# A change to a kernel

A Trainium2 kernel in raw Bass. Each change is traced through the code before it is run; then its result is given, and at the end why.

## The inputs

From the reference program:

~~~python
D_MODEL = 1024
BATCH = 1
SEQ = 256
DEPTH = 2
N_MIXERS = 2
N_RWKV_LAYERS = (DEPTH + 1) // 2
N_DSA_LAYERS = DEPTH // 2
N_META = 16
D_FF = 2816
NORM_EPS = 1e-6
HEAD_DIM = 64
ROPE_DIM = HEAD_DIM // 4
ROPE_THETA = 500000.0
RWKV_HEADS = D_MODEL // HEAD_DIM
D_DECAY_LORA = 64
D_AAA_LORA = 64
D_GATE_LORA = 160
RWKV_LN_EPS = 64e-5
ATT_HEADS = D_MODEL // HEAD_DIM
ATT_KV_HEADS = 4
ATT_GROUP = ATT_HEADS // ATT_KV_HEADS
IDX_HEADS = 8
IDX_DIM = 64
TOPK_MAX = 256
Q_BLOCK = 128
ATT_Q_W = ATT_HEADS * HEAD_DIM
ATT_KV_W = ATT_KV_HEADS * HEAD_DIM
IDX_Q_W = IDX_HEADS * IDX_DIM
ATT_SPLITS = (ATT_Q_W, ATT_Q_W + ATT_KV_W, ATT_Q_W + 2 * ATT_KV_W,
              ATT_Q_W + 2 * ATT_KV_W + IDX_Q_W, ATT_Q_W + 2 * ATT_KV_W + IDX_Q_W + IDX_DIM)
ATT_IN_W = ATT_Q_W + 2 * ATT_KV_W + IDX_Q_W + IDX_DIM + IDX_HEADS
DEPTH_2 = 1
HEAD_DIM_A = 64
N_HEADS_A = 8
WIDTH_A = N_HEADS_A * HEAD_DIM_A
DILATED_BRANCHES = ((128, 1), (512, 4), (2048, 16))
N_HEADS_B = 8
def setup_inputs(seed=0):
    out = dict(first_inputs(seed))
    for name, value in second_inputs(seed + 1).items():
        if name != "x":
            out[name + "_2"] = value
    return out
def setup_inputs(seed=0):
    import zlib
    import numpy as np
    out = dict(_drawn_inputs(seed))
    spreads = {}
    factors = {'rk_w1': 3.436,
     'rk_w2': 3.603,
     'rk_k_k': 3.227,
     'rk_lnx_g': 2.735,
     'at_q_g': 8.0,
     'at_k_g': 8.0,
     'norm_mix_g_2': 3.861,
     'qnorm_a_g_2': 8.0,
     'knorm_a_g_2': 7.873,
     'cq_norm_g_2': 8.0,
     'ckv_norm_g_2': 7.044,
     'qnorm_b_g_2': 8.0,
     'knorm_b_g_2': 8.0,
     'norm_ffn_g_2': 4.856}
    for name, (base, spread) in spreads.items():
        noise = np.random.default_rng([zlib.crc32(name.encode()), seed]).standard_normal(out[name].shape)
        drawn = base * np.exp(spread * noise) if base else spread * noise
        out[name] = __import__('jax').numpy.asarray(drawn.astype(out[name].dtype))
    for name, factor in factors.items():
        out[name] = (out[name] * factor).astype(out[name].dtype)
    return out
~~~

## The kernel

This version passes the check below. Parts that the changes do not touch are left out, as marked.

~~~python
import math
from contextlib import ExitStack, contextmanager
import numpy as np
import concourse.bass as bass
from concourse import mybir
F32 = mybir.dt.float32
F32R = mybir.dt.float32r
I32 = mybir.dt.int32
ALU = mybir.AluOpType
ACT = mybir.ActivationFunctionType
AX = mybir.AxisListType
D = 1024
KC = D // 128
META = 16
SEQ = 256
T = META + SEQ
FF = 2816
FC = FF // 128
# ... lines 19 to 23 left out
TOPK = 64
BLK = 96
CH = 32
NCH = 9
NB = 3
TP = NB * BLK
NEG = -1.0e30
CAP = 3.0e38
TAKEN = -3.4e38
STAGES = [
    ("f0_in", 22, 22, 2048), ("f0_dn", 16, 8, 1408),
    ("rk_k", 4, 4, 2048), ("lora_wa", 1, 1, 1024), ("rk_r", 4, 4, 2048), ("wa2", 1, 8, 1024),
    ("lora_g", 1, 1, 1280), ("rk_v", 4, 4, 2048),
    ("g2", 1, 4, 2048), ("rk_o", 4, 4, 2048),
    ("f1_in", 22, 22, 2048), ("f1_dn", 16, 8, 1408),
    ("f2_in", 22, 22, 2048), ("f2_dn", 16, 8, 1408),
    ("at_tail", 1, 1, 1024), ("at_qi", 2, 2, 2048), ("at_k", 1, 1, 2048), ("at_q", 4, 4, 2048),
# ... lines 41 to 47 stand in the diff
_u = _g = 0
for _name, _n, _m, _w in STAGES:
    U0[_name], G0[_name], UN[_name], GN[_name], UW[_name] = _u, _g, _n, _m, _w
    _u += _n
    _g += _m
UNITS = _u
RAW = 4
SPL = 2
def halves(w):
    cut = 1024 if w > 1024 else w // 2
    return (slice(0, cut), slice(cut, w))
VEC = {}
_c = 0
for _name, _n in [("norm_g", 48), ("rk_mix", 48), ("w0", 8), ("a0", 8), ("k_k", 8), ("k_a", 8),
                  ("r_k", 8), ("lnx_g", 8), ("lnx_b", 8), ("norm_mix", 8), ("norm_ffn", 8),
                  ("cq_g", 6), ("ckv_g", 2), ("q_g", 1), ("k_g", 1), ("qa_g", 1), ("ka_g", 1),
                  ("qb_n", 1), ("qb_r", 1), ("kb_n", 1), ("kb_r", 1)]:
# ... lines 65 to 71 left out
def shape_constants():
# ... lines 73 to 77 left out
    c["sel"] = np.zeros((128, 88), np.float32)
    c["sel"][np.arange(128), 30 + half] = 1.0
    for g, hd in enumerate(ROPE_ORDER):
        c["sel"][32 * g:32 * g + 32, 60 + hd] = 1.0
# ... lines 82 to 127 left out
    heads = np.repeat(np.arange(16), 64)
    rope = [4 * (g // 4) + ROPE_ORDER[g % 4] for g in np.repeat(np.arange(8), 32)]
    c["spread"] = (np.arange(16)[:, None] == np.concatenate([heads, rope])[None, :]).astype(np.float32)
# ... lines 131 to 143 left out
class Link:
# ... lines 145 to 157 left out
    def loop(self, times, per):
        first = self.n
        with self.eng.Fori(0, times) as i:
            self.i, self.per = i, per
            yield i
            assert self.n - first == per, f"steps {self.n - first}, not {per}"
# ... lines 164 to 178 left out
SPLITS = [("f0", 8), ("m0", 8), ("m1", 8), ("m2", 8), ("m3", 8), ("m4", 8), ("m5", 8), ("ro", 8),
          ("f1", 8), ("f2", 8), ("at", 8), ("f3", 8), ("b", 8), ("cq", 3), ("ckv", 1), ("ff", 8)]
X0, XM0 = {}, {}
_x = _m = 0
for _name, _n in SPLITS:
    X0[_name], XM0[_name] = _x, _m
# ... lines 185 to 192 left out
def build(nc, t):
    ctx = ExitStack()
    with ctx:
        used = [0]
        class Region:
            def __init__(self, start):
                self.here = start
            def __call__(self, name, shape, dtype=F32):
                size = 4 * int(np.prod(shape[1:]))
                x = nc.alloc_sbuf_tensor_at(name, shape, dtype, offset=self.here)
                self.here += (size + 31) // 32 * 32
                used[0] = max(used[0], self.here)
                return x
        def sem(name):
            return ctx.enter_context(nc.semaphore(name))
        keep = Region((nc.sbuf_base + 63) // 32 * 32)
        keep_at = keep.here
# ... lines 210 to 216 left out
        sel = keep("sel", [128, 88])
# ... lines 218 to 221 left out
        arena = keep.here
        xr = Region(arena)
# ... lines 224 to 226 left out
        after_x0 = xr.here
        xh[1] = xr("xh1", [128, KC, T], F32R)
        xl[1] = xr("xl1", [128, KC, T], F32R)
        after_x1 = xr.here
        ff = Region(after_x0)
# ... lines 232 to 235 left out
        ff = Region(after_x0)
# ... lines 237 to 241 left out
        rk = Region(after_x1)
        hn = rk("hn", [128, KC, T])
        xx = rk("xx", [128, KC, T])
        in_x2 = Region(rk.here)
        xh.append(in_x2("xh2", [128, KC, T], F32R))
        xl.append(in_x2("xl2", [128, KC, T], F32R))
        AR = Region(after_x0)("AR", [128, KC, NB, 2, BLK])
        after_ar = after_x0 + 4 * 2 * KC * TP
        r2 = Region(after_ar)
# ... lines 251 to 253 left out
        rk.here = gam_at = r2.here
        R_ = rk("R_", [128, KC, TP])
        A_ = rk("A_", [128, KC, TP])
        Gam = Region(gam_at)("Gam", [128, KC, NCH, HD])
        lh_at = rk.here
# ... lines 259 to 262 left out
        lh_end = rk.here
# ... lines 264 to 268 left out
        bv_at = rk.here
        BV = rk("BV", [128, KC, 2, TP])
        B_, V_ = BV[:, :, 0, :], BV[:, :, 1, :]
        in_x3 = Region(bv_at)
        xh.append(in_x3("xh3", [128, KC, T], F32R))
        xl.append(in_x3("xl3", [128, KC, T], F32R))
        GG = Region(bv_at)("GG", [128, KC, NCH, HD])
        w_at = rk.here
        W_ = rk("W_", [128, KC, TP])
        bonus = Region(w_at)("bonus", [128, KC, T])
        early = Region(w_at)
# ... lines 280 to 282 left out
        assert w_at >= after_x0 + 4 * (2 * FC * T + 4 * T) and early.here <= rk.here
        in_x0 = Region(arena)
        in_x0("gn_squares", [128, KC, TP])
        kden = in_x0("kden", [128, T])
        knorm = Region(lh_at)("knorm", [128, T])
        at_top = Region(rk.here)
# ... lines 289 to 291 left out
        low_, mid, top, in_lh = Region(arena), Region(after_ar), Region(rk.here), Region(lh_at)
# ... lines 293 to 296 left out
        for p, (k_at, m_at, x_at, l_at) in enumerate(((low_,) * 4, (mid,) * 4, (mid,) * 4, (mid, in_lh, top, in_lh))):
            tok4.append(Region(four[p])(f"tok{p}", [BLK, 2, NB, 5, HD]))
            kb.append(k_at(f"kb{p}", [BLK, 2, NB, 2 * BLK]))
            mrb.append(m_at(f"mrb{p}", [BLK, 2, NB * BLK]))
            uz.append(Region(x_at.here)(f"uz{p}", [BLK, 2, NB, 2 * HD]))
# ... lines 302 to 307 left out
        in_low = Region(arena)
        S_ = [in_low(f"S{e}", [128, KC, HD]) for e in range(2)]
        assert low_.here <= after_x0 and mid.here <= gam_at and in_lh.here <= lh_end
        ds_ = Region(after_x1)
# ... lines 312 to 338 left out
        b2 = Region(after_x1)
# ... lines 340 to 343 left out
        rings = b2.here
        craw = b2("craw", [128, 2, 2, SEQ])
        squares = Region(rings)("squares", [128, 8, SEQ])
        b2.here = rings + 4 * 8 * SEQ
# ... lines 348 to 350 left out
        lgb = Region(b2.here)("lgb", [128, 2, 2, SEQ])
        ksq = b2("ksq", [128, 4, SEQ])
        krot = b2("krot", [128, SEQ])
        qn = b2("qn", [128, 4, SEQ])
        qr = b2("qr", [128, 2, SEQ])
# ... lines 356 to 361 left out
        prb = Region(b2.here)("prb", [128, 2, 2, SEQ])
        bt = [b2(f"bt{n}", [128, 2, SEQ]) for n in range(2)]
        cvr = b2("cvr", [128, SEQ])
        ccol = b2("ccol", [128, 2, 4])
        ccol2 = b2("ccol2", [128, 2, 4])
        fq = b2("fq", [128, 2, 8])
        fneg = b2("fneg", [128, 2, 8])
        gqk = b2("gqk", [128, 1])
        rcol_c = b2("rcol_c", [128, 2, 4])
        rcol_b = b2("rcol_b", [128, 2, 4])
        bmin = b2("bmin", [128, 32])
        bbias = b2("bbias", [128, 32])
        bsum = b2("bsum", [128, 32])
        binv = b2("binv", [128, 32])
        tb = Region(max(b2.here, after_x0 + 4 * (2 * FC * T + 12 * T)))
        bias = tb("bias", [128, 8, 256])
        causal = tb("causal", [128, 256])
        rot_b = tb("rot_b", [128, 128])
        cs_b = tb("cs_b", [128, 2, SEQ])
        posi = tb("posi", [128, SEQ], I32)
        posf = tb("posf", [128, SEQ])
        ang = tb("ang", [128, SEQ])
        red = tb("red", [128, SEQ])
        freq = tb("freq", [128, 2])
        spread = tb("spread", [16, 1280])
        an = Region(arena)
        prnb = an("prnb", [128, 2, 2, SEQ])
        ptb = an("ptb", [128, 2, 2, SEQ])
        assert an.here <= after_x0
        assert used[0] <= nc.sbuf_usable_end, (used[0], nc.sbuf_usable_end)
        PS = ctx.enter_context(nc.psum_tensor("PS", [128, 8, 512], F32))
        def by_head(tile, rows=16):
            return sel[:, 30 - 2 * tile:30 - 2 * tile + rows]
        def row(r, rows, m):
            return ident[0:rows, r:r + 1].broadcast_to([rows, m])
        s_raw = [sem(f"raw_arrived{i}") for i in range(RAW)]
        s_hi = sem("hi_split")
        s_lo = sem("lo_split")
        s_unit = sem("unit_used")
        s_free = sem("group_drained")
        s_xm = sem("x_made")
        s_xh = sem("x_high")
        s_x = sem("x_low")
        s_sq = sem("squared")
        s_ssa = sem("squares_added")
        s_nmm = sem("norm_summed")
        s_var = sem("mean_square")
        s_std = sem("root")
# ... lines 410 to 466 left out
        b_sqk, b_sqq, b_sumk, b_sumq = sem("k_squared"), sem("q_squared"), sem("k_summed"), sem("q_summed")
        b_qg, b_rotd, b_f, b_om = (sem("q_rope_gain"), sem("rope_added"), sem("query_factor"),
# ... lines 469 to 620 left out
        def _(pe):
# ... lines 622 to 637 left out
            def project(name, n, b, x, norm=None, straight=0, wide=False, between=None):
                def first_two():
# ... lines 640 to 642 left out
                    for k in range(KC):
                        pe.wait_ge(s_x, X0[x] + k + 1)
# ... lines 645 to 651 left out
                def body(us, i):
                    for u in us:
# ... lines 654 to 660 left out
                        for mi in range(2):
# ... lines 662 to 664 left out
                            for k in range(KC):
                                if x and u == 0 and mi == 0:
                                    pe.wait_ge(s_x, X0[x] + k + 1)
# ... lines 668 to 718 left out
            for mi, b in ((0, 2), (1, 0)):
                for k in range(KC):
                    pe.wait_ge(s_x, X0[f"m{1 + mi}"] + k + 1)
# ... lines 722 to 739 left out
            pe.wait_ge(s_x, X0["m5"] + KC)
            pe.wait_ge(s_kksq, 1)
            for c in range(KC):
                last = mm(PS[0:16, 4, 0:T], by_head(c), ktmp[:, c, 0:T], start=c == 0, stop=c == KC - 1)
# ... lines 744 to 747 left out
            for mi in range(2):
                for k in range(KC):
                    pe.wait_ge(s_x, X0["m4"] + k + 1)
# ... lines 751 to 982 left out
            for c in range(KC):
                pe.wait_ge(s_ysq, c + 1)
                last = mm(PS[0:16, 6, 0:T], by_head(c), A_[:, c, 0:T], start=c == 0, stop=c == KC - 1)
# ... lines 986 to 1012 left out
            for k in range(KC):
                if k in (0, 4):
                    pe.wait_ge(s_lo, 2 * U + k // 4 + 1)
                pe.wait_ge(s_x, X0["at"] + k + 1)
# ... lines 1017 to 1051 left out
            def query_sum(u):
                pe.wait_ge(s_hsq, u + 2)
                for t_ in (2 * u, 2 * u + 1):
                    last = mm(PS[0:16, 6, 0:SEQ], by_head(t_), sqq[:, t_, :], start=t_ == 0, stop=t_ == 7)
# ... lines 1056 to 1089 left out
            for t_ in range(2):
                last = mm(PS[0:4, 4, 0:T], by_head(t_, 4), sqk[:, t_, :], start=t_ == 0, stop=t_ == 1)
# ... lines 1092 to 1214 left out
                        last = products(PS[:, bank(G) + mi, 0:SEQ], weights(U, ALLR, slice(c, c + 128)),
                                        (xh[1][:, k, 0:SEQ], xl[1][:, k, 0:SEQ]), k == 0, k == KC - 1)
                    last.then_inc(s_unit, 1)
            swiglu("f3")
            def b_pairs(name, u, norm=None):
                U, G = U0[name] + u, G0[name] + u
                for mi in range(2):
                    pe.wait_ge(s_lo, 2 * U + mi + 1)
                    if mi == 0:
                        pe.wait_ge(s_free, G - 1)
                    for k in range(KC):
                        if norm and mi == 0:
                            pe.wait_ge(s_x, X0["b"] + k + 1)
                        c = mi * 1024 + k * 128
                        last = products(PS[:, G % 2, mi * SEQ:mi * SEQ + SEQ], weights(U, ALLR, slice(c, c + 128)),
                                        (xh[0][:, k, 0:SEQ], xl[0][:, k, 0:SEQ]), k == 0, k == KC - 1)
                    last.then_inc(s_unit, 1)
# ... lines 1232 to 1238 stand in the diff
                for k in range(4 * q, 4 * q + 4):
                    for j in range(2):
                        tb_ = slice(j * 128, j * 128 + 128)
                        last = products(PS[:, G % 2, j * 256:j * 256 + 256], weights(U, ALLR, slice(k * 256, k * 256 + 256)),
                                        (xh[0][:, k, tb_], xl[0][:, k, tb_]), k == 0 and j == 0, k == KC - 1, tokens=True,
                                        skip_group_check=True)
                last.then_inc(s_unit, 1)
            def b_queries(u, q):
                U, G = U0["b_uq"] + u, G0["b_uq"] + u
                pe.wait_ge(s_lo, 2 * U + q + 1)
                if q == 0:
                    pe.wait_ge(s_free, G - 1)
                for k in range(4 * q, (4, 6)[q]):
                    for mi in range(2):
                        c = k * 256 + mi * 128
                        last = products(PS[:, G % 2, mi * SEQ:mi * SEQ + SEQ], weights(U, ALLR, slice(c, c + 128)),
                                        (lath[:, k, :], latl[:, k, :]), k == 0 and mi == 0, k == 5, skip_group_check=True)
                last.then_inc(s_unit, 1)
            def b_keys(g):
                U, G = U0["b_ukv"], G0["b_ukv"] + g
# ... lines 1259 to 1265 left out
            def b_latent_values(j):
                U, G = U0["b_ukv"], G0["b_ukv"] + 2 + j
                pe.wait_ge(s_free, G - 1)
                tb_ = slice(j * 128, j * 128 + 128)
                for k in range(2):
                    c = k * 1024 + 512
                    last = products(PS[:, G % 2, 0:512], weights(U, ALLR, slice(c, c + 512)),
                                    (lath[:, 6 + k, tb_], latl[:, 6 + k, tb_]), k == 0, k == 1, tokens=True)
# ... lines 1274 to 1288 left out
            def scores(J):
                p_, b = J % 8 // 2, J % 2
                nk = 128 * (b + 1)
                tb_ = slice(128 * b, 128 * b + 128)
                for e in range(2):
                    if J:
                        pe.wait_ge(s_lg, 2 * J - 1 + e)
                    r = slice(64 * e, 64 * e + 64)
                    if J < 8:
                        mm(PS[:, 4 + e, 0:nk], qka[r, p_, tb_], qka[r, 4 + p_, 0:nk], start=True, stop=True).then_inc(s_lgm, 1)
                    else:
                        mm(PS[:, 4 + e, 0:nk], qn[r, p_, tb_], kn[r, p_, 0:nk], start=True, stop=False)
                if J >= 8:
                    for e in range(2):
                        r = slice(64 * e + 32 * (p_ % 2), 64 * e + 32 * (p_ % 2) + 32)
                        mm(PS[:, 4 + e, 0:nk], qr[r, p_ // 2, tb_], krf[r, p_ // 2, 0:nk], start=False, stop=True).then_inc(s_lgm, 1)
            def transposes(J):
                pe.wait_ge(s_prn, 2 * J + 2)
                if J:
                    pe.wait_ge(s_pte, J)
                for e in range(2):
                    for n in range(J % 2 + 1):
                        last = nc.tensor.transpose(PS[:, 6, e * 256 + n * 128:e * 256 + n * 128 + 128],
                                                   prnb[:, J % 2, e, n * 128:n * 128 + 128], ident[:, :])
                last.then_inc(s_ptm, 1)
            def values(J):
                pe.wait_ge(s_pte, J + 1)
                if J:
                    pe.wait_ge(s_ol, J)
                p_, b, v_ = J % 8 // 2, J % 2, vat if J < 8 else vbt
                for n in range(b + 1):
                    for e in range(2):
                        g = 64 * (2 * p_ + e)
                        last = mm(PS[64 * e:64 * e + 64, 7, 0:128], v_[:, n, g:g + 64],
                                  ptb[:, J % 2, e, n * 128:n * 128 + 128], start=n == 0, stop=n == b)
                last.then_inc(s_om, 1)
            def attend(J):
                if J + 1 < 16:
                    scores(J + 1)
                if 0 <= J - 1 < 16:
# ... lines 1329 to 1334 stand in the diff
            U, G = U0["b_tail"], G0["b_tail"]
            pe.wait_ge(s_lo, 2 * U + 2)
            pe.wait_ge(s_free, G - 1)
            for k in range(KC):
                last = products(PS[:, G % 2, 0:SEQ], weights(U, ALLR, slice(k * 128, k * 128 + 128)),
                                (xh[0][:, k, 0:SEQ], xl[0][:, k, 0:SEQ]), k == 0, k == KC - 1)
            last.then_inc(s_unit, 2)
            for j in range(2):
                last = mm(PS[:, 7, 4 * j:4 * j + 4], rstd[:, j * 128:j * 128 + 128], ident[:, 0:4],
                          start=True, stop=True)
            last.then_inc(s_rcm, 1)
            b_pairs("b_qa", 0)
            pe.wait_ge(s_css, 2)
            for j in range(2):
                for q in range(2):
                    last = mm(PS[:, 5, 4 * j:4 * j + 4], bt[0][:, q, j * 128:j * 128 + 128], ones[:, 0:4],
# ... lines 1351 to 1366 left out
            U = U0["b_ukv"]
            pe.wait_ge(s_lo, 2 * U + 2)
            pe.wait_ge(s_x, X0["ckv"] + 1)
            b_keys(0)
            b_keys(1)
            for j in range(8):
                if j % 2 == 0:
                    pe.wait_ge(s_hsq, AT5 + j // 2 + 1)
                last = mm(PS[0:16, 2, 0:SEQ], by_head(j), squares[:, j, :], start=j == 0, stop=j == 7)
# ... lines 1376 to 1378 left out
            pe.wait_ge(b_rotd, 1)
            pe.wait_ge(b_sqk, 1)
            mm(PS[0:8, 3, 0:SEQ], ones[0:32, 0:8], krs[:, :], start=True, stop=False)
            for j in range(4):
                if j % 2 == 0:
                    pe.wait_ge(b_sqk, 2 + j // 2)
                last = mm(PS[0:8, 3, 0:SEQ], by_head(j, 8), ksq[:, j, :], start=False, stop=j == 3)
            last.then_inc(b_sumk, 1)
            b_values(0, 0)
            pe.wait_ge(s_hinv, AT2 + 1)
            pe.wait_ge(s_rcd, 2)
            pe.wait_ge(b_cc, 1)
            for n, j in enumerate((0, 4, 2, 6)):
                for q in range(2):
                    last = mm(PS[:, 4 + n, q * SEQ:q * SEQ + SEQ], spread_two(16, j + q), hinva[:, :], start=True, stop=True)
                last.then_inc(s_hb, 1)
            b_values(0, 1)
            pe.wait_ge(s_hinv, AT2 + 2)
            for q in range(2):
                last = mm(PS[:, 2, q * SEQ:q * SEQ + SEQ], spread_rope(q), hinvb[:, :], start=True, stop=True)
            last.then_inc(s_hb, 1)
            for n in range(2):
                if n:
                    pe.wait_ge(s_hsc, AT5 + 5)
                for q in range(2):
                    last = mm(PS[:, 3 - n, q * SEQ:q * SEQ + SEQ], spread_two(8, 2 * n + q), hinvb[:, :], start=True, stop=True)
# ... lines 1405 to 1445 stand in the diff
            attend(9)
            b_output(0, 0, (2,))
            b_output(0, 1, (2,))
            attend(10)
            attend(11)
            b_output(0, 0, (3,)).then_inc(s_unit, 1)
            b_output(0, 1, (3,)).then_inc(s_unit, 2)
            attend(12)
            attend(13)
            b_output(1, 0, (0,))
            b_output(1, 1, (0,))
            attend(14)
            attend(15)
            b_output(1, 0, (1,)).then_inc(s_unit, 1)
            b_output(1, 1, (1,))
            attend(16)
            values(15)
# ... lines 1463 to 1479 left out
        def _(dve):
# ... lines 1481 to 1561 left out
            def residual(name, n, w, units, factor, norm, g, split, last=False):
# ... lines 1563 to 1565 left out
                def add(m, i):
# ... lines 1567 to 1588 left out
                    if m >= 2:
                        dve.wait_ge(s_x, val(X0[split] + m - 1, i, per))
                    gm = col(g + m) if i is None else vec[:, bass.ds(i * per + (g + m), 1)]
                    v.tensor_scalar(xg(m, n), x, gm, None, ALU.mult).then_inc(s_xm, 1)
                def after_act(m, i):
                    if g is not None:
                        dve.wait_ge(s_xh, val(X0[split] + m + 1, i, per))
                        o = slice(m, m + 1) if i is None else bass.ds(i * per + m, 1)
                        low(xl[0][:, o, 0:n].rearrange("p o n -> p (o n)"), xg(m, n),
                            xh[0][:, o, 0:n].rearrange("p o n -> p (o n)"), s_x)
# ... lines 1599 to 1608 left out
            def split_input(name, b, made, n, chunks=range(KC), at0=0):
                for k in chunks:
                    dve.wait_ge(s_xh, X0[name] + k - at0 + 1)
                    low(xl[b][:, k, 0:n], made(k), xh[b][:, k, 0:n], s_x)
# ... lines 1613 to 1640 left out
            for m in range(KC + 1):
                if m in (0, 4):
                    dve.wait_ge(s_h[m // 4], 16)
                if m < KC:
                    if m >= 2:
                        dve.wait_ge(s_x, m - 1)
                    v.tensor_scalar(xg(m, T), h[:, m, :], col(gain["f0"] + m), None, ALU.mult).then_inc(s_xm, 1)
                if m:
# ... lines 1649 to 1651 left out
                    low(xl[0][:, m - 1, :], xg(m - 1, T), xh[0][:, m - 1, :], s_x)
# ... lines 1653 to 1665 left out
            def mix(s, half):
# ... lines 1667 to 1671 left out
                for c in range(4 * half, 4 * half + 4):
                    n = X0[f"m{s}"] + c
                    if n >= X0["m0"] + 4:
                        dve.wait_ge(s_x, n - 3)
                    v.scalar_tensor_tensor(mixed_chunk(c), xx[:, c, :], col(VEC["rk_mix"] + 8 * which + c), hn[:, c, :],
                                           ALU.mult, ALU.add).then_inc(s_xm, 1)
                for c in range(4 * half, 4 * half + 4):
                    dve.wait_ge(s_xh, X0[f"m{s}"] + c + 1)
                    low(xl[b][:, c, :], mixed_chunk(c), xh[b][:, c, :], s_x)
# ... lines 1681 to 1947 left out
            norms, values = bank(G0["at_o"]), bank(G0["at_o"] + 1)
# ... lines 1949 to 1980 left out
            for j in range(19):
# ... lines 1982 to 1985 left out
                if 0 <= j - 3 < 16:
# ... lines 1987 to 1989 left out
                    low(xl[1][:, c // 2, o], PS[:, values + c % 2, 0:128], xh[1][:, c // 2, o], a_ol)
# ... lines 1991 to 2001 left out
            def latent_low(g):
                dve.wait_ge(s_xh, X0["cq"] + g + 1)
                low(latl[:, 2 * g:2 * g + 2, :], scaled_latent(g), lath[:, 2 * g:2 * g + 2, :], s_x)
            for u in range(4):
# ... lines 2006 to 2010 left out
                if u >= 2:
                    dve.wait_ge(s_xh, X0["cq"] + u - 1)
# ... lines 2013 to 2045 left out
            v.tensor_tensor(krot[:, :], krot[:, :], PS[:, 3, 0:SEQ], ALU.add).then_inc(b_rotd, 1)
            drain_normed("b_ka", 1, qka[:, 6:8, :])
            dve.wait_ge(s_cinv, 1)
            for g in range(2):
                dve.wait_ge(s_part, 11 + g)
                v.tensor_tensor(kn[:, 2 * g:2 * g + 2, :], chunk_pair(G0["b_ukv"] + g),
# ... lines 2052 to 2054 left out
            dve.wait_ge(s_hsum, AT5 + 1)
            v.tensor_scalar(hinva[:, :], PS[0:16, 2, 0:SEQ], 1 / 64, EPS, ALU.mult, ALU.add).then_inc(s_hvar, 1)
            dve.wait_ge(s_rcd, 2)
            for j in range(2):
                G = G0["b_ukv"] + 2 + j
                dve.wait_ge(*((s_unit, 2 * (U0["b_ukv"] + 1)) if j else (s_part, 13)))
                v.tensor_scalar(vbt[:, j, :], PS[:, G % 2, 0:512], rcol_c[:, j, 0:1], None, ALU.mult).then_inc(s_free, 1)
            dve.wait_ge(s_hroot, AT2 + 1)
            v.reciprocal(hinva[:, :], hinva[:, :]).then_inc(s_hinv, 1)
            dve.wait_ge(b_sumk, 1)
            v.tensor_scalar(hinvb[:, :], PS[0:8, 3, 0:SEQ], 1 / 96, EPS, ALU.mult, ALU.add).then_inc(s_hvar, 1)
            dve.wait_ge(s_hroot, AT2 + 2)
            v.reciprocal(hinvb[:, :], hinvb[:, :]).then_inc(s_hinv, 1)
            def spread_pair(n):
                return PS[:, n, :].rearrange("p (q n) -> p q n", q=2)
            for n, (j, g) in enumerate(((0, "qa_g"), (4, "ka_g"), (2, "qa_g"), (6, "ka_g"))):
                dve.wait_ge(s_hb, AT5 + n + 1)
# ... lines 2072 to 2078 stand in the diff
                                          rcol_b[:, j, 0:1], None, ALU.mult)
                    ins.then_inc(s_free if j else s_dve, 1)
                step.n += 1
            values_drain(0)
            dve.wait_ge(s_hb, AT5 + 5)
            dve.wait_ge(b_rotd, 1)
            v.tensor_tensor(krf[:, :, :], krot[:, :].unsqueeze(1).broadcast_to([128, 2, SEQ]), spread_pair(2),
                            ALU.mult).then_inc(s_hsc, 1)
            for n in range(2):
                dve.wait_ge(s_hb, AT5 + 6 + n)
                x = kn[:, 2 * n:2 * n + 2, :]
                v.scalar_tensor_tensor(x, x, gqk[:, 0:1], spread_pair(3 - n), ALU.mult, ALU.mult).then_inc(s_hsc, 1)
            def logits(J):
                p_, b = J % 8 // 2, J % 2
                nk = 128 * (b + 1)
                for e in range(2):
                    c = 2 * J + e
# ... lines 2096 to 2106 left out
            def query_factor():
                dve.wait_ge(b_sumq, 1)
# ... lines 2109 to 2114 left out
                step(v.scalar_tensor_tensor(fneg[:, :, :], fq[:, :, :], -1.0, ccol[:, :, 0:1].broadcast_to([128, 2, 8]),
                                            ALU.mult, ALU.mult))
            def probabilities(J):
                nk = 128 * (J % 2 + 1)
                dve.wait_ge(s_ex, 2 * J + 2)
                step(v.reciprocal(binv[:, 2 * J:2 * J + 2], bsum[:, 2 * J:2 * J + 2]))
                if J >= 2:
                    dve.wait_ge(s_ptm, J - 1)
                for e in range(2):
                    c = 2 * J + e
                    v.tensor_scalar(prnb[:, J % 2, e, 0:nk], prb[:, J % 2, e, 0:nk], binv[:, c:c + 1], None,
                                    ALU.mult).then_inc(s_prn, 1)
            def queries_drain(u, dst):
                U, G = U0["b_uq"] + u, G0["b_uq"] + u
                dve.wait_ge(s_unit, 2 * (U + 1))
                v.tensor_copy(dst, chunk_pair(G)).then_inc(s_free, 1)
            dve.wait_ge(s_bld, 128)
# ... lines 2132 to 2143 stand in the diff
                    c = J - 3
# ... lines 2145 to 2166 stand in the diff
                def tail(u):
                    dve.wait_ge(s_hf2, val(u + 1, i, 4))
                    o = slice(2 * u * SEQ, 2 * u * SEQ + 2 * SEQ) if i is None else bass.ds(i * (8 * SEQ) + 2 * u * SEQ, 2 * SEQ)
                    low(hid2_l[:, o], hidf2[:, u % 2, :, :].rearrange("p m n -> p (m n)"), hid2_h[:, o], s_hlo2)
                for k, u in enumerate(us):
                    U, G = U0["b_ff1"] + u, G0["b_ff1"] + u
                    dve.wait_ge(s_unit, val(2 * (U + 1), i, 8))
                    if u == 0:
                        rms("ff", SEQ)
                    v.scalar_tensor_tensor(act2[:, u % 2, :, :], PS[:, bank(G):bank(G) + 2, 0:SEQ], 0.0,
                                           rstd[:, 0:SEQ].unsqueeze(1).broadcast_to([128, 2, SEQ]),
                                           ALU.max, ALU.mult).then_inc(s_free, 1)
                    if k:
                        tail(u - 1)
                tail(us[-1])
            ff1(range(4), None)
            with step.loop(3, 0) as i:
# ... lines 2184 to 2189 left out
        def _(act):
# ... lines 2191 to 2195 left out
            def hi(U, i=None, k=4, w=None, only=(0, 1)):
                if U >= UNITS:
                    return
                w = widths[U] if w is None else w
                act.wait_ge(s_raw[U % RAW], val(16 * (U // RAW + 1), i, 4 * k))
                for q, part in enumerate(halves(w)):
                    if q not in only:
                        continue
                    if U >= SPL:
                        act.wait_ge(s_unit, val(2 * (U - SPL) + q + 1, i, 2 * k))
                    f(whi[U % SPL][:, part], raw[U % RAW][:, part], ACT.Copy).then_inc(s_hi, 1)
# ... lines 2207 to 2268 left out
            for dst, name in ((ones, "ones"), (ident, "ident"), (bo64, "bo64"), (sel, "sel")):
# ... lines 2270 to 2480 left out
            values = bank(G0["at_o"] + 1)
            for j in range(19):
# ... lines 2483 to 2489 left out
                if 0 <= j - 3 < 16:
                    c = j - 3
                    act.wait_ge(a_om, c + 1)
                    f(xh[1][:, c // 2, 128 * (c % 2):128 * (c % 2) + 128], PS[:, values + c % 2, 0:128],
# ... lines 2494 to 2509 left out
            def latent(g):
# ... lines 2511 to 2514 left out
                act.wait_ge(s_xm, XM0["cq"] + g + 1)
                f(lath[:, 2 * g:2 * g + 2, :], scaled_latent(g), ACT.Copy).then_inc(s_xh, 1)
            def heads_square(name, u, j):
                act.wait_ge(s_free, G0[name] + u + 1)
                f(squares[:, j:j + 2, :], qka[:, j:j + 2, :], ACT.Square).then_inc(s_hsq, 1)
# ... lines 2520 to 2530 left out
            act.wait_ge(s_free, G0["b_tail"] + 1)
            f(krs[:, :], kr[0:32, :], ACT.Square).then_inc(b_sqk, 1)
            hi(U0["b_ka"])
            heads_square("b_qa", 0, 0)
            act.wait_ge(b_cc, 2)
            f(ccol[:, :, :], ccol2[:, :, :], ACT.Sqrt).then_inc(s_cst, 1)
            act.wait_ge(s_cv, 1)
            f(cvr[:, :], cvr[:, :], ACT.Sqrt).then_inc(s_cst, 1)
            hi(U0["b_ka"] + 1)
            heads_square("b_qa", 1, 2)
            hi(U0["b_ukv"])
            heads_square("b_ka", 0, 4)
            hi(U0["b_va"])
            heads_square("b_ka", 1, 6)
            for g in range(2):
                act.wait_ge(s_free, G0["b_ukv"] + g + 1)
# ... lines 2547 to 2556 stand in the diff
            for J in range(19):
                if 0 <= J - 2 < 16:
                    c = J - 2
                    w = 128 * (c % 2 + 1)
                    act.wait_ge(s_ptm, c + 1)
                    if c >= 2:
                        act.wait_ge(s_om, c - 1)
                    f(ptb[:, c % 2, :, 0:w], PS[:, 6, :].rearrange("p (e x) -> p e x", e=2)[:, :, 0:w], ACT.Copy).then_inc(s_pte, 1)
                if 0 <= J - 3 < 16:
# ... lines 2566 to 2572 stand in the diff
                    nk = 128 * (J % 2 + 1)
                    for e in range(2):
                        c = 2 * J + e
                        if J < 8:
                            act.wait_ge(s_lg, c + 1)
                        else:
                            act.wait_ge(b_lb, J - 7)
                        if J >= 2:
                            act.wait_ge(s_prn, c - 3)
                        hd = 2 * (J % 8 // 2) + e
                        f(prb[:, J % 2, e, 0:nk], lgb[:, J % 2, e, 0:nk], ACT.Exp,
# ... lines 2584 to 2601 stand in the diff
                    hi(U0["b_o"] + 2, only=(1,))
                    hi(U0["b_o"] + 3)
            hi(U0["b_ff1"])
            residual("b_o", SEQ, 2, 1, "ff", "ff", done=4)
            def ff1(us, i):
                for u in us:
                    hi(U0["b_ff1"] + u + 1, i, 4, 2048)
                    if u == 0:
                        root("ff", SEQ)
                    act.wait_ge(s_free, val(G0["b_ff1"] + u + 1, i, 4))
                    step.do(f(hidf2[:, u % 2, :, :], act2[:, u % 2, :, :], ACT.Square))
                    o = slice(2 * u * SEQ, 2 * u * SEQ + 2 * SEQ) if i is None else bass.ds(i * (8 * SEQ) + 2 * u * SEQ, 2 * SEQ)
                    f(hid2_h[:, o], act2[:, u % 2, :, :].rearrange("p m n -> p (m n)"), ACT.Square).then_inc(s_hf2, 1)
            ff1(range(4), None)
            with step.loop(3, 4) as i:
                ff1(range(4, 8), i)
            for u in range(16):
                hi(U0["b_ff2"] + u + 1)
def tiles(w, cols):
    k, n = w.shape[0] // 128, w.shape[1] // cols
    return np.ascontiguousarray(w.reshape(k, 128, n, cols).transpose(2, 1, 0, 3)).reshape(n, 128, k * cols)
def pairs(w):
    n = w.shape[1] // 256
    x = w.reshape(KC, 128, n, 2, 128).transpose(2, 1, 3, 0, 4)
    return np.ascontiguousarray(x).reshape(n, 128, 2048)
# ... lines 2627 to 2632 left out
def layout(inp):
# ... lines 2634 to 2637 left out
    for i in range(4):
        w = f["ffn_w_in"][i // 2, i % 2]
        w = w.reshape(D, 2, FC, 128).transpose(0, 2, 1, 3).reshape(D, 2 * FF)
        out[f"w_f{i}_in"] = pairs(w)
        out[f"w_f{i}_dn"] = down_units(f["ffn_w_out"][i // 2, i % 2], 2)
    for name in "rkvo":
        out["w_rk_" + name] = pairs(f["rk_w_" + name][0])
    out["w_lora_wa"] = tiles(np.concatenate([f["rk_w1"][0], f["rk_a1"][0]], 1), 128)
    out["w_lora_g"] = tiles(f["rk_g1"][0], 160)
    out["w_wa2"] = np.concatenate([f["rk_w2"][0], f["rk_a2"][0]], 0)[None]
    g2 = np.zeros((1, 128, 2, D), np.float32)
    g2[0, 0:80] = f["rk_g2"][0].reshape(2, 80, D).transpose(1, 0, 2)
    out["w_g2"] = g2.reshape(1, 128, 2 * D)
    w = f["at_w_in"][0]
    head = [8 * (j // 4) + 4 * e + j % 4 for j in range(8) for e in range(2)]
    by_pair = (64 * np.array(head)[:, None] + np.arange(64)[None, :]).reshape(-1)
    out["w_at_q"] = pairs(w[:, 0:1024][:, by_pair])
    out["w_at_k"] = pairs(w[:, 1024:1280])
    out["w_at_v"] = tiles(w[:, 1280:1536], 256)
    out["w_at_qi"] = pairs(w[:, 1536:2048])
    out["w_at_tail"] = tiles(np.concatenate([w[:, 2048:2120], np.zeros((D, 56), np.float32)], 1), 128)
# ... lines 2659 to 2665 stand in the diff
    rope = [4 * (j // 4) + ROPE_ORDER[j % 4] for j in range(8)]
    out["w_b_uq"] = tiles(np.concatenate([uq[:, rope, 64:96].reshape(768, 256), uq[:, :, 0:64].reshape(768, 512)], 1), 256)
    kv = f["w_ukv_2"].reshape(256, 8, 128)
    out["w_b_ukv"] = tiles(np.concatenate([kv[:, :, 0:64].reshape(256, 512), kv[:, :, 64:].reshape(256, 512)], 1), 1024)
    out["w_b_o"] = np.ascontiguousarray(f["w_o_2"].reshape(2, 4, 128, 2, 512).transpose(0, 3, 2, 1, 4)).reshape(4, 128, 2048)
    out["w_b_ff1"] = pairs(f["w_ff1_2"])
    out["w_b_ff2"] = down_units(f["w_ff2_2"], 2)
    vecs = [f["norm_g"], f["rk_mix"], f["rk_w0"], f["rk_a0"], f["rk_k_k"], f["rk_k_a"], f["rk_r_k"],
            f["rk_lnx_g"], f["rk_lnx_b"], f["norm_mix_g_2"], f["norm_ffn_g_2"], f["cq_norm_g_2"], f["ckv_norm_g_2"]]
    vecs += [np.concatenate([f[n].reshape(-1)] * 2) for n in ("at_q_g", "at_k_g", "qnorm_a_g_2", "knorm_a_g_2")]
    for n in ("qnorm_b_g_2", "knorm_b_g_2"):
        x = f[n].reshape(-1)
        vecs += [np.concatenate([x[0:64]] * 2), np.concatenate([x[64:96]] * 4)]
    out["vec"] = np.ascontiguousarray(np.concatenate([columns(x) for x in vecs], 1))
    rb = np.concatenate([f["rel_bias_2"], np.ones((1, 8), np.float32)], 0)
    out["relb"] = np.ascontiguousarray(rb)
    out["pos"] = f["positions_2"].reshape(1, SEQ)
# ... lines 2683 to 2699 left out
~~~

## The check

Each version is built for the chip and then run in the instruction-level simulator with its race detector on. The run must end, and the outputs must be finite and agree with the reference within bounds. A version can fail by a data race, a semaphore race, a deadlock, NaN or inf, wrong values, a read of memory that it has not written, or a refusal by the build. The simulator fills memory that was never written with NaN and refuses most reads of bytes that still belong to an earlier tile.

## Change 1, to the kernel above

~~~diff
--- before.py
+++ after.py
@@ -41,7 +41,7 @@
     ("at_v", 1, 1, 2048), ("at_o", 4, 4, 2048),
     ("f3_in", 22, 22, 2048), ("f3_dn", 16, 8, 1408),
     ("b_cq", 3, 3, 2048), ("b_ckv", 1, 1, 2048), ("b_tail", 1, 1, 1024), ("b_qa", 2, 2, 2048), ("b_ka", 2, 2, 2048),
-    ("b_ukv", 1, 4, 2048), ("b_va", 2, 2, 2048), ("b_uq", 3, 3, 1536),
+    ("b_ukv", 1, 4, 2048), ("b_va", 1, 1, 2048), ("b_uq", 3, 3, 1536), ("b_vb", 1, 1, 2048),
     ("b_o", 4, 4, 2048), ("b_ff1", 16, 16, 2048), ("b_ff2", 16, 8, 2048),
 ]
 U0, G0, UN, GN, UW = {}, {}, {}, {}, {}
@@ -1232,7 +1232,8 @@
                     if norm and mi == 0:
                         norm_sum(norm, SEQ)
             def b_values(u, q):
-                U, G = U0["b_va"] + u, G0["b_va"] + u
+                name = ("b_va", "b_vb")[u]
+                U, G = U0[name], G0[name]
                 pe.wait_ge(s_lo, 2 * U + q + 1)
                 if q == 0:
                     pe.wait_ge(s_free, G - 1)
@@ -1329,6 +1330,14 @@
                     transposes(J - 1)
                 if 0 <= J - 2 < 16:
                     values(J - 2)
+            def query_sums():
+                pe.wait_ge(b_sqq, 3)
+                for j in range(2):
+                    tb_ = slice(j * 128, j * 128 + 128)
+                    for q in range(6):
+                        heads = by_head(q - 2, 8) if q >= 2 else sel[:, 60 - 4 * q:68 - 4 * q]
+                        last = mm(PS[:, 3, 8 * j:8 * j + 8], squares[:, q, tb_], heads, start=q == 0, stop=q == 5)
+                last.then_inc(b_sumq, 1)
             for u in range(3):
                 b_pairs("b_cq", u, norm="b" if u == 0 else None)
             b_pairs("b_ckv", 0)
@@ -1405,41 +1414,36 @@
                 last.then_inc(s_hb, 1)
             pe.wait_ge(s_hsc, AT5 + 2)
             scores(0)
-            b_values(1, 0)
+            pe.wait_ge(s_x, X0["cq"] + 3)
+            b_queries(0, 0)
             attend(0)
-            b_values(1, 1)
+            b_queries(0, 1)
             pe.wait_ge(s_hsc, AT5 + 4)
             attend(1)
-            pe.wait_ge(s_x, X0["cq"] + 3)
-            b_queries(0, 0)
+            b_queries(1, 0)
             attend(2)
-            b_queries(0, 1)
-            attend(3)
-            b_queries(1, 0)
-            attend(4)
             b_queries(1, 1)
             pe.wait_ge(b_qg, 1)
             pe.wait_ge(s_hsc, AT5 + 7)
             for q in range(2):
                 last = mm(PS[:, 2, q * SEQ:q * SEQ + SEQ], rot_b[:, :], qg[:, q, :], start=True, stop=True)
             last.then_inc(s_hrot, 1)
+            attend(3)
+            b_queries(2, 0)
+            attend(4)
+            b_queries(2, 1)
             attend(5)
-            b_queries(2, 0)
-            attend(6)
-            b_queries(2, 1)
-            transposes(6)
-            values(5)
+            b_values(1, 0)
+            query_sums()
+            b_values(1, 1)
+            scores(7)
+            transposes(5)
+            pe.wait_ge(s_free, G0["b_vb"] + 1)
+            values(4)
+            pe.wait_ge(b_rotd, 2)
+            attend(7)
             pe.wait_ge(s_free, G0["b_o"])
             b_output(0, 0, (0, 1)).then_inc(s_unit, 1)
-            pe.wait_ge(b_sqq, 3)
-            for j in range(2):
-                tb_ = slice(j * 128, j * 128 + 128)
-                for q in range(6):
-                    heads = by_head(q - 2, 8) if q >= 2 else sel[:, 60 - 4 * q:68 - 4 * q]
-                    last = mm(PS[:, 3, 8 * j:8 * j + 8], squares[:, q, tb_], heads, start=q == 0, stop=q == 5)
-            last.then_inc(b_sumq, 1)
-            pe.wait_ge(b_rotd, 2)
-            scores(8)
             attend(8)
             pe.wait_ge(b_f, 1)
             b_output(0, 1, (0, 1))
@@ -2072,7 +2076,8 @@
                 x = qka[:, j:j + 2, :]
                 v.scalar_tensor_tensor(x, x, col(VEC[g]), spread_pair(4 + n), ALU.mult, ALU.mult).then_inc(s_hsc, 1)
             def values_drain(u):
-                U, G = U0["b_va"] + u, G0["b_va"] + u
+                name = ("b_va", "b_vb")[u]
+                U, G = U0[name], G0[name]
                 dve.wait_ge(s_unit, 2 * (U + 1))
                 for j in range(2):
                     ins = v.tensor_scalar(vat[:, j, u * 256:u * 256 + 256], PS[:, G % 2, j * 256:j * 256 + 256],
@@ -2132,12 +2137,10 @@
             for J in range(19):
                 if J < 16:
                     logits(J)
-                if J == 8:
+                if J == 7:
                     query_factor()
                 if 8 <= J < 16:
                     exponent_bias(J)
-                if J == 1:
-                    values_drain(1)
                 if 0 <= J - 1 < 16:
                     probabilities(J - 1)
                 if 0 <= J - 3 < 16:
@@ -2145,22 +2148,24 @@
                     dve.wait_ge(s_oh, c + 1)
                     o = slice(128 * (c % 2), 128 * (c % 2) + 128)
                     low(xl[1][:, c // 2, o], PS[:, 7, 0:128], xh[1][:, c // 2, o], s_ol)
-                if J == 3:
+                if J == 1:
                     G = G0["b_uq"]
                     dve.wait_ge(s_unit, 2 * (U0["b_uq"] + 1))
                     v.tensor_scalar(qg[:, :, :], chunk_pair(G), col(VEC["qb_r"]), None, ALU.mult).then_inc(b_qg, 1)
                     queries_drain(0, qr[:, :, :])
-                if J == 5:
+                if J == 3:
                     queries_drain(1, qn[:, 0:2, :])
-                if J == 6:
+                if J == 4:
                     cos, sin = (cs_b[:, n, :].unsqueeze(1).broadcast_to([128, 2, SEQ]) for n in range(2))
                     dve.wait_ge(s_hrot, AT5 + 2)
                     step.do(v.tensor_tensor(spread_pair(2), spread_pair(2), sin, ALU.mult))
                     dve.wait_ge(b_sqq, 1)
                     step(v.tensor_tensor(qr[:, :, :], qg[:, :, :], cos, ALU.mult))
                     v.tensor_tensor(qr[:, :, :], qr[:, :, :], spread_pair(2), ALU.add).then_inc(b_rotd, 1)
-                if J == 7:
+                if J == 5:
                     queries_drain(2, qn[:, 2:4, :])
+                if J == 6:
+                    values_drain(1)
             residual("b_o", SEQ, 2, 1, 1.0, "ff", VEC["norm_ffn"], "ff", last=True)
             def ff1(us, i):
                 us = list(us)
@@ -2547,10 +2552,10 @@
                 f(ksq[:, 2 * g:2 * g + 2, :], kn[:, 2 * g:2 * g + 2, :], ACT.Square).then_inc(b_sqk, 1)
             act.wait_ge(s_hvar, AT2 + 1)
             f(hinva[:, :], hinva[:, :], ACT.Sqrt).then_inc(s_hroot, 1)
-            hi(U0["b_va"] + 1)
+            hi(U0["b_uq"])
             act.wait_ge(s_hvar, AT2 + 2)
             f(hinvb[:, :], hinvb[:, :], ACT.Sqrt).then_inc(s_hroot, 1)
-            hi(U0["b_uq"])
+            hi(U0["b_uq"] + 1)
             def queries_square(u, dst, src):
                 act.wait_ge(s_free, G0["b_uq"] + u + 1)
                 f(dst, src, ACT.Square).then_inc(b_sqq, 1)
@@ -2566,7 +2571,7 @@
                     c = J - 3
                     act.wait_ge(s_om, c + 1)
                     f(xh[1][:, c // 2, 128 * (c % 2):128 * (c % 2) + 128], PS[:, 7, 0:128], ACT.Copy).then_inc(s_oh, 1)
-                if J == 8:
+                if J == 7:
                     act.wait_ge(s_hvar, AT2 + 3)
                     f(fq[:, :, :], fq[:, :, :], ACT.Sqrt).then_inc(s_hroot, 1)
                 if J < 16:
@@ -2584,18 +2589,19 @@
                           bias=bmin[:, c:c + 1] if J < 8 else bbias[:, c:c + 1],
                           scale=-1.0 if J < 8 else fneg[:, J % 2, hd:hd + 1], accum_out=bsum[:, c:c + 1]).then_inc(s_ex, 1)
                 if J == 1:
-                    hi(U0["b_uq"] + 1)
+                    hi(U0["b_uq"] + 2)
+                if J == 2:
+                    queries_square(0, squares[:, 0:2, :], qr[:, :, :])
                 if J == 3:
-                    hi(U0["b_uq"] + 2)
+                    hi(U0["b_vb"])
                 if J == 4:
-                    queries_square(0, squares[:, 0:2, :], qr[:, :, :])
+                    queries_square(1, squares[:, 2:4, :], qn[:, 0:2, :])
                 if J == 5:
                     hi(U0["b_o"])
                 if J == 6:
-                    queries_square(1, squares[:, 2:4, :], qn[:, 0:2, :])
+                    queries_square(2, squares[:, 4:6, :], qn[:, 2:4, :])
                 if J == 7:
                     hi(U0["b_o"] + 1)
-                    queries_square(2, squares[:, 4:6, :], qn[:, 2:4, :])
                 if J == 9:
                     hi(U0["b_o"] + 2, only=(0,))
                 if J == 12:
@@ -2659,7 +2665,8 @@
     out["w_at_o"] = pairs(f["at_w_o"][0][by_pair])
     w = f["w_in_2"]
     out["w_b_qa"], out["w_b_ka"] = pairs(w[:, 0:512]), pairs(w[:, 512:1024])
-    out["w_b_va"], out["w_b_cq"] = tiles(w[:, 1024:1536], 256), pairs(w[:, 1536:2304])
+    out["w_b_va"], out["w_b_vb"] = tiles(w[:, 1024:1280], 256), tiles(w[:, 1280:1536], 256)
+    out["w_b_cq"] = pairs(w[:, 1536:2304])
     out["w_b_ckv"] = pairs(w[:, 2304:2560])
     out["w_b_tail"] = tiles(np.concatenate([w[:, 2560:2592]] * 4, 1), 128)
     uq = f["w_uq_2"].reshape(768, 8, 96)
~~~

### Trace

1. Hunks in the diff's order.
- STAGES: `b_va` goes from two units and groups to one. `b_vb` (one unit, one group, width 2048) is added after `b_uq`.
- `b_values` and `values_drain` pick U and G by name.
- `query_sums` becomes a function: PSUM bank 3, reads `squares`, increments `b_sumq`.
- The PE schedule runs queries first, then `b_values(1, *)`, then the sums. `attend(6)` is written out with an `s_free` wait in it, and `attend(7)` follows the `b_rotd` wait.
- DVE: `query_factor` moves to J=7, the query drains to J=1, 3, 5, the rotation to J=4, `values_drain(1)` to J=6.
- ACT: the `hi` calls are renamed and shifted, the root moves to J=7, the squares to J=2, 4, 6.
- Layout: `w_b_vb` is split off from `w_b_va`.

2. Numbering. Summing the group counts gives b_cq 163-165, ckv 166, tail 167, qa 168-169, ka 170-171, ukv 172-175. Then b_va is 176, b_uq is 177-179, b_vb is 180 and b_o is 181. Before, b_va was 176-177, b_uq 178-180 and b_o 181. Totals and b_o numbers are unchanged. Banks by G%2: va 0, uq 1, 0, 1, vb 0. With v = U0["b_va"], the units are v; v+1 to v+3; v+4; and b_o from v+5.

3. Is the unit order kept on each engine? PE takes values(0), queries 0, 1, 2, values(1), outputs: v to v+5 in order. The ACT order is `hi(U0["b_va"])`, uq, uq+1, then uq+2 at J=1, vb at J=3, b_o at J=5, b_o+1 at J=7. No unit is skipped or doubled. The width of 1536 splits at 1024, so q=0 takes k 0-3 and q=1 takes k 4-5, matching `b_queries`. The weight DMA loop, the low split and the DRAM declarations are left out; the printed loops run over STAGES by name.

4. Layout. `tiles(w[:, 1280:1536], 256)` gives [1, 128, 2048], the same bytes that the second row of the old array held. Shapes agree with STAGES.

5. PSUM reuse in banks 0 and 1. uq0 (177, bank 1) waits `s_free` 176, so 175 is drained. uq1 (178, bank 0) waits 177, after `values_drain(0)`. uq2 (179) waits 178, whose increment is uq0's second read, after the `qg` read. vb (180) waits 179, after `queries_drain(1`. b_output waits 181. Each writer follows the drain of its bank.

6. Early loop trips, looking for a cycle. PE runs scores(0), queries(0,0), attend(0) = scores(1), queries(0,1), attend(1) = scores(2), transposes(0). DVE at J=1 does logits(1), probabilities(0), then waits for unit v+1, which PE finishes after scores(1); transposes(0) needs only probabilities(0). ACT at J=1 does `hi(uq+2)` = v+3 and waits for v+1, available. ACT at J=2 squares `qr` after `s_free` 178, given by DVE J=1. The `s_x` wait for cq+3 is already implied by the earlier wait for `X0["ckv"] + 1`.

7. Middle trips. attend(2) = scores(3), transposes(1), values(0); it needs ACT J=2 and DVE J=2, both free. Then queries(1,1) completes v+2. ACT J=3 `hi(vb)` waits for v+2, DVE J=3 drains it, and ACT J=4 squares it after `s_free` 179. Rotation: `b_qg` comes from DVE J=1, and `s_hsc` AT5+7 comes before the loop and frees banks 2 and 3. DVE J=4 waits `s_hrot`, whose matmul precedes attend(3). It overwrites `qr` only after `b_sqq` 1, the ACT J=2 read, so that write-after-read is closed.

8. Trips 5 and 6. queries(2,1) follows attend(4). DVE J=5 needs scores(5) and values(2), both inside attend(4), then drains unit v+3 and raises `s_free` to 180. ACT J=5 `hi(b_o)` waits for v+3. attend(5) = scores(6), transposes(4), values(3). PE then does values(1,0) and waits `b_sqq` 3. ACT J=6 needs `s_ptm` 5, `s_om` 4 and logits(6), all reachable, and squares `qn[2:4]` after 180. PE proceeds. DVE J=6 passes probabilities(5) and `s_oh` 4, then drains vb after unit v+4, giving `s_free` 181.

9. Is `vat` ready when read? values(J) reads column 64*(2p+e), p = J//2. J=0 to 3 use columns below 256, written by `values_drain(0)`. J=4 starts at 256, which `values_drain(1)` now writes only at J=6. The added `pe.wait_ge(s_free, G0["b_vb"] + 1)` stands just before `values(4)`: 181, the needed count. It does not block the drain, because DVE needs only values(3) for low(3). The drain's j=0 write increments `s_dve` and j=1 increments `s_free`; values(4) reads the j=0 block. This rests on DVE finishing in order. The Trainium skill describes VectorE as strict FIFO, but also warns that the DRAIN after each operation is no data-visibility fence for a same-engine read. Here the reader waits on the completion of a later write, with further semaphore latency; the residual risk is how the detector credits j=0.

10. Trip 7. PE: scores(7), transposes(5), values(4), wait `b_rotd` 2 (DVE J=4), attend(7) = scores(8), transposes(6), values(5). ACT J=7 needs `s_ptm` 6 and `s_om` 5, both issued, then `s_hvar`. DVE J=7: logits(7) from scores(7), then `query_factor` with `b_sumq` already raised; ACT returns the root before its exp(7). probabilities(6) follows, feeding transposes(6). ACT `hi(b_o + 1)` waits for v+4, done. No cycle is seen. transposes and values 5 to 7 are each issued once; attend(8) continues with scores(9), transposes(7), values(6).

11. Operands of scores(8). It reads `qn[0:2]` and `qr`, with `s_free` 181 and `b_rotd` 2 both met. `fneg` is ready before exponent_bias(8). Bank 3 is written by `query_sums` after `s_hsc` AT5+7, and nothing else touches it until `b_f`, which still precedes `b_output(0, 1, ...)`. The body of b_output is left out.

12. Aliases for earlier writes. `squares` is rewritten at ACT J=2, after `s_hvar` AT2+1, which follows `s_hsum`, the PE reads' completion. `lgb` shares ksq's start and `prb` shares bt's, and neither overlaps `qn` or `qr`. The address of `qg` is in left-out lines.

13. Weighing. No fault found on the printed lines. The riskiest new access is `values(4)` reading the second half of `vat`, closed by the new `s_free` wait at 181, with in-order completion of the two drain instructions underneath. Lesser doubt lies in hidden aliases of `qg` and the left-out loaders. The forecast is that the version passes.

Verdict before the run: it passes the check (chance of passing: 82 in 100).

### Result

The version read memory that it had not written, or went out of bounds.

~~~text
RuntimeError: Attempt to read data for sbuf tensor xh0_66 (id: 23) accessed memory that's potentially conflicting with
  - prnb_228 (line 202, 
~~~

## Trying a fix

The message, cut after "line 202,", says a read of `xh0` met bytes now owned by `prnb`. `an = Region(arena)` places `prnb` and `ptb`, 4096 bytes each, where `xr` also starts, so `prnb` likely opens on `xh0`. `b_values` reads `xh[0]`. Before, `values_drain(1)` preceded `probabilities(0)` at J=1, so those reads had ended. Moving `b_values(1, *)` behind `attend(5)` puts them after `prnb` and `ptb` have been written; a wait cannot restore the inputs. Both tiles need 8192 bytes that are dead during the loop. `posi`, `posf`, `ang`, `red` (4096), `freq` (32) and `spread` (5120) give 9248 and have no printed use there. This keeps the late `b_values(1, *)` and adds no space.

~~~diff
--- before.py
+++ after.py
@@ -379,4 +379,5 @@
         rot_b = tb("rot_b", [128, 128])
         cs_b = tb("cs_b", [128, 2, SEQ])
+        an = Region(tb.here)
         posi = tb("posi", [128, SEQ], I32)
         posf = tb("posf", [128, SEQ])
@@ -385,8 +386,7 @@
         freq = tb("freq", [128, 2])
         spread = tb("spread", [16, 1280])
-        an = Region(arena)
         prnb = an("prnb", [128, 2, 2, SEQ])
         ptb = an("ptb", [128, 2, 2, SEQ])
-        assert an.here <= after_x0
+        assert an.here <= tb.here
         assert used[0] <= nc.sbuf_usable_end, (used[0], nc.sbuf_usable_end)
         PS = ctx.enter_context(nc.psum_tensor("PS", [128, 8, 512], F32))
~~~

`xh0` and `xl0` then stay intact through `b_values(1, 1)`. `prnb` covers exactly `posi` to `red`; `ptb` covers `freq` and 4064 bytes of `spread`, whose last printed matmuls are counted by `s_hb` before the loop. The total does not grow. The risk is a left-out late read of the rotation inputs, or a missing order between the setup readers and these writes; a second fault in the moved schedule could also appear. Chance of passing: 82 in 100.

The patched version passed the check.

The run bears out the cause: with `prnb` and `ptb` off the arena, the late `b_values(1, *)` passes. The patch cures the fault, adds no wait and takes back no line of the change; given up is the later use of the setup tables, and that nothing left out reads them then was a guess, which the run supports. The patched version was not run on a chip.

## Why change 1 failed

The rule, from the message and the check's text, is that most reads of a tensor's bytes are refused while the bytes read still belong to another tensor. The protection before the change was the wait of `values_drain(1)` on `s_unit` at 2·(U+1): it held DVE's first write of `prnb` behind PE's reads for that unit. The message does not name the instruction; on the printed lines the first read of `xh[0]` after `prnb` is written stands in `b_values(1, 0)`. A chip would be harmed too, by the code: the products would use probabilities as activations (not run).

The trace in hindsight. Step 12, "Aliases for earlier writes", is where it went wrong. It checked `squares`, `lgb` and `prb`, and never `prnb` or `ptb`, whose `an = Region(arena)` and `assert an.here <= after_x0` were printed. Step 9 followed the late `b_values(1, *)` only through its output `vat`; no step asked whether its operand `xh[0]` was still alive. Steps 6 and 7 accepted transposes(0) and (1), which require `prnb` to be written, before the values matmuls of step 8. No step listed what the wait in the removed `values_drain(1)` at J=1 protected.

Step 13 therefore named the wrong riskiest access. Step 1 also puts the sums after both values calls; `query_sums()` stands between them. The group numbers of step 2 recount correctly. The doubt in step 9 was no fault: the patched version keeps that wait and passes.

To carry over. When a change moves a read later past other work, check that its input bytes are still alive against every tensor that overlaps them and is written in between, whether or not it starts at the same address. When a wait is moved or removed, list the later writes and reads that it was holding back.
